# A change to a kernel

A Trainium2 kernel in raw Bass. Each change is traced through the code before it is run; then its result is given, and at the end why.

## The inputs

From the reference program:

~~~python
D_MODEL = 1024
BATCH = 1
SEQ = 256
DEPTH = 2
DEC_BATCH = 1
DEC_SEQ = 64
PAST_LEN = 512
CHUNK = 64
N_A_LAYERS = DEPTH // 2
N_B_LAYERS = DEPTH - N_A_LAYERS
N_DENSE = (DEPTH + 1) // 2
N_MOE = DEPTH // 2
GDN_HEADS = 8
GDN_DK = 128
GDN_DV = 128
GDN_QK_W = GDN_HEADS * GDN_DK
GDN_V_W = GDN_HEADS * GDN_DV
GDN_CONV_DIM = 2 * GDN_QK_W + GDN_V_W
GDN_IN_W = GDN_CONV_DIM + GDN_V_W + 2 * GDN_HEADS
CONV_W = 4
FOX_HEADS = 16
FOX_HEAD_DIM = D_MODEL // FOX_HEADS
FOX_W = FOX_HEADS * FOX_HEAD_DIM
KV_PROJ_W = 2 * FOX_W + FOX_HEADS
Q_BLOCK = 128
D_FF = 2816
N_EXPERTS = 8
TOP_K = 2
D_FF_EXPERT = 2816
NORM_EPS = 1e-6
kernel_name = "yoco_gdn_fox_stream_step"
~~~

The reference program's inputs, by name, type and shape:

~~~text
x_prompt: float32 [1, 256, 1024]
x_sample: float32 [1, 64, 1024]
c_prompt: float32 [1, 1024]
c_sample: float32 [1, 1024]
cache_k: float32 [1, 512, 16, 64]
cache_v: float32 [1, 512, 16, 64]
cache_logf: float32 [1, 512, 16]
state_delta: float32 [1, 1, 8, 128, 128]
state_conv: float32 [1, 1, 3, 3072]
ada_w: float32 [2, 1024, 6144]
ada_b: float32 [2, 6144]
pre_mix_g: float32 [2, 1024]
post_mix_g: float32 [2, 1024]
pre_ffn_g: float32 [2, 1024]
post_ffn_g: float32 [2, 1024]
gdn_w_in: float32 [1, 1024, 4112]
gdn_conv_w: float32 [1, 4, 3072]
gdn_a_log: float32 [1, 8]
gdn_dt_bias: float32 [1, 8]
gdn_o_gain: float32 [1, 128]
gdn_w_out: float32 [1, 1024, 1024]
kv_norm_g: float32 [1024]
kv_ada_w: float32 [1024, 2048]
kv_ada_b: float32 [2048]
kv_w: float32 [1024, 2064]
kv_b_f: float32 [16]
fox_w_q: float32 [1, 1024, 1024]
fox_w_o: float32 [1, 1024, 1024]
ffn_w_gate: float32 [1, 1024, 2816]
ffn_w_up: float32 [1, 1024, 2816]
ffn_w_down: float32 [1, 2816, 1024]
moe_router_w: float32 [1, 1024, 8]
moe_router_b: float32 [1, 8]
moe_w_gate: float32 [1, 8, 1024, 2816]
moe_w_up: float32 [1, 8, 1024, 2816]
moe_w_down: float32 [1, 8, 2816, 1024]
~~~

## The kernel

This version passes the check below. Parts that the changes do not touch are left out, as marked.

~~~python
import numpy as np
import concourse.bass as bass
import concourse.mybir as mybir
from concourse.alu_op_type import AluOpType as ALU
from contextlib import ExitStack
F32 = mybir.dt.float32
F32R = mybir.dt.float32r
I32 = mybir.dt.int32
U32 = mybir.dt.uint32
ACT = mybir.ActivationFunctionType
AX = mybir.AxisListType
P = 128
D = 1024
KT = D // P
TP, TS = 256, 64
# ... lines 16 to 21 stand in the diff
QKV_T = 3 * H
GDN_IN = 4 * D + 2 * H
CONV = 4
FH, FD = 16, 64
FF = 2816
FT = FF // P
NE = 8
EPS = 1e-6
# ... lines 30 to 44 left out
        self.sem, self.n = sem, 0
    def take(self, count):
        before = self.n
        self.n += count
        return before
class Serial:
    def __init__(self, sem):
        self.sem, self.n = sem, 0
    def on(self, eng):
        def run(ins):
            ins.then_inc(self.sem, 1)
            self.n += 1
            eng.wait_ge(self.sem, self.n)
        return run
def hbm_inputs(nc, arrays):
    return {name: nc.dram_tensor(f"in_{name}", a.shape, F32, kind="ExternalInput").ap() for name, a in arrays.items()}
def hbm_outputs(nc):
    out, order = {}, []
    shapes = {"y": (D,), "k": (FH, FD), "v": (FH, FD), "logf": (FH,)}
# ... lines 64 to 84 left out
def moe_parts(i, e, j):
# ... lines 86 to 90 left out
    return [(0, D, 2, down[:, 2 * (j - UP_SLABS):2 * (j - UP_SLABS) + 2, :])]
def slab_list(i):
# ... lines 93 to 99 left out
    full("w_in", i["gdn_w_in"][0], 0, 4 * D)
    full("w_out", i["gdn_w_out"][0], 0, D)
# ... lines 102 to 106 left out
    for c in range(0, D, 256):
# ... lines 108 to 126 left out
    before = {first["ffn_up"]: ADA_EARLY, first["kv_w"]: ADA_EARLY + 1}
# ... lines 128 to 137 left out
class Kernel:
    def __init__(self, nc, ctx, i, o):
# ... lines 140 to 152 left out
        self.ident = sb("ident", [P, P])
        self.eps = sb("eps", [P, 1])
        self.ones = sb("ones", [P, P])
# ... lines 156 to 159 left out
        self.coef = sb("coef", [P, KT, 2])
# ... lines 161 to 164 left out
        self.ps = [ctx.enter_context(nc.psum_tensor(f"bank{b}", [P, 512], F32)) for b in range(8)]
# ... lines 166 to 170 left out
        self.ada_read = self.sem("ada_read")
        self.ada_copied, self.ada_turned, self.ada_kept = self.sem("ada_copied"), self.sem("ada_turned"), self.sem("ada_kept")
        self.dve_chain = Serial(self.sem("dve_chain"))
        self.act_chain = Serial(self.sem("act_chain"))
        self.pool_chain = Serial(self.sem("pool_chain"))
        self.sig = {n: Signal(self.sem(f"mix_{n}")) for n in ("scaled", "added", "squared", "summed", "part", "logs", "root", "coef",
# ... lines 177 to 179 left out
        self.rstd = self.x_flat[:, KT * T:KT * T + T]
# ... lines 181 to 188 left out
        self.emptied, self.emptied_count = self.sem("emptied"), 0
        self.GAINS = {"pre_mix": 0, "post_mix": 16, "pre_ffn": 32, "post_ffn": 48, "kv": 64}
    def sb(self, name, shape, dt=F32):
        return self.ctx.enter_context(self.nc.sbuf_tensor(name, shape, dt))
    def sem(self, name):
        return self.ctx.enter_context(self.nc.semaphore(name))
# ... lines 195 to 284 left out
    def ada_pe(self, pe, count=1):
        for g, j, n in self.ada_unit("pe", count):
            if j < ADA_GROUP:
                self.ada_arrived(pe, n)
                if j == 0 and g:
                    pe.wait_ge(self.ada_kept, g)
                block, half = divmod(j, 2)
                for q in range(KT // 2):
                    last = pe.matmul(self.ada_banks(g)[0][32 * q:32 * q + 32, :],
                                     self.c_pad[:, half * (KT // 2) + q, C_AT - 2 * block:C_AT - 2 * block + 32],
                                     self.ada_tile(n)[:, q, :], start=(j == 0), stop=(j == ADA_GROUP - 1))
                last.then_inc(self.ada_read, 1)
            else:
                pe.wait_ge(self.ada_copied, g + 1)
                for q in range(4):
                    last = pe.matmul(self.ada_banks(g)[1][:, 8 * q:8 * q + 8], self.ada_rows[:, q * P:(q + 1) * P], self.ada_sum[:],
                                     start=True, stop=True)
                last.then_inc(self.ada_turned, 1)
# ... lines 303 to 307 left out
    def ada_dve(self, dve, count=1):
        for g, j, n in self.ada_unit("dve", count):
            if j == ADA_GROUP:
# ... lines 311 to 313 left out
                bias = self.vec_a[:, tiles].rearrange("p (j q) -> p q j", q=4).unsqueeze(3).to_broadcast([P, 4, 4, 2])
                got = self.ada_banks(g)[1][:, 0:32].rearrange("p (q j s) -> p q j s", q=4, j=4)
                dve.tensor_tensor(mod, got, bias, ALU.add).then_inc(self.ada_kept, 1)
    def first_pe(self, pe, n):
        part, j = divmod(n, ADA_GROUP // 2)
        block, half = FIRST_BLOCKS[n // 2], n % 2
        bank = (self.ps[0], self.ps[7])[part]
# ... lines 321 to 327 left out
        bank = (self.ps[0], self.ps[6])[part]
# ... lines 329 to 334 left out
    def first_dve(self, dve, part):
        dve.wait_ge((self.half_turned, self.ada_turned)[part], 1)
        bank, blocks = (self.ps[0], self.ps[6])[part], slice(part, 4, 2)
        mod = self.mod[:, 0:16, :].rearrange("p (j q) s -> p q j s", q=4)[:, :, blocks, :]
        bias = self.vec_a[:, 0:16].rearrange("p (j q) -> p q j", q=4)[:, :, blocks].unsqueeze(3).to_broadcast([P, 4, 2, 2])
# ... lines 340 to 342 left out
        pe.matmul(out, w_hi, x_hi, start=start, stop=False)
        pe.matmul(out, w_hi, x_lo, start=False, stop=False)
        return pe.matmul(out, w_lo, x_hi, start=False, stop=stop)
# ... lines 346 to 356 left out
SH_M, SC_M, GT_M, SH_F, SC_F, GT_F = range(6)
KV_MOD = N_ADA
def setup_phase(k):
    nc, i = k.nc, k.i
    x_tok = k.y_tok
    with nc.sbuf_tensor("row_squares", [P, D], F32) as row_squares, \
            nc.sbuf_tensor("rows_a", [112, P], F32) as rows_a, \
            nc.sbuf_tensor("rows_b", [89, P], F32) as rows_b, \
            nc.sbuf_tensor("conv_rows", [4 * QKV_T, 2, P], F32) as conv_rows, \
            nc.sbuf_tensor("block_masks", [P, 6, P], F32) as masks, \
            nc.sbuf_tensor("x_squares", [P, 3], F32) as ss, nc.sbuf_tensor("x_diag", [P, 3, P], F32) as diag, \
            nc.semaphore("rows_in") as rows_in, nc.semaphore("first_in") as first_in, nc.semaphore("x_root") as root, nc.semaphore("x_diag_ready") as diag_ready, \
            nc.semaphore("small_in") as small_in, nc.semaphore("const_ready") as const_ready, \
            nc.semaphore("turned") as turned, nc.semaphore("copied") as copied, \
            nc.semaphore("c_cleared") as cleared, nc.semaphore("c_ready") as cond_ready, nc.Block() as block:
# ... lines 372 to 406 left out
        for t, (t0, nt) in enumerate(TOKEN_TILES):
# ... lines 408 to 475 left out
        def _(act):
# ... lines 477 to 496 left out
            act.activation(ss[:], ss[:], ACT.Exp, scale=-0.5).then_inc(root, 1)
# ... lines 498 to 500 left out
        def _(dve):
# ... lines 502 to 517 left out
            dve.wait_ge(root, 1)
# ... lines 519 to 529 left out
class Renewal:
    def __init__(self, k, gain, scale, shift, halves=True, residual=True, router=False):
        self.k, self.gain, self.scale, self.shift, self.hi, self.lo = k, gain, scale, shift, None, None
        self.residual, self.rstd, self.router = residual, k.rstd, router
        self.renewed, self.renewed0 = k.sig["lo"].sem, k.sig["lo"].take(KT // 2 - 1) if router else None
        self.k_coef = k.coef_next if residual else k.coef
        take = {n: s.take for n, s in k.sig.items()}
        self.one_by_one = 1 if halves else 0
        self.n_act = KT if halves else KT - 1
        self.coef0, self.times0 = take["coef"](1), take["times"](KT // 2 + self.one_by_one)
# ... lines 540 to 550 left out
        sig = self.k.sig
# ... lines 552 to 557 left out
    def scale_act(self, act, kt):
        k, sig = self.k, self.k.sig
        act.wait_ge(sig["times"].sem, self.timed(kt))
        for s, (c0, n) in enumerate(STREAMS):
            last = act.activation(k.yT[:, kt, c0:c0 + n], k.yT[:, kt, c0:c0 + n], ACT.Identity,
                                  scale=self.k_coef[:, kt, s:s + 1], bias=self.shift[:, kt, s:s + 1])
        last.then_inc(sig["by_act"].sem, 1)
    def scale_dve(self, dve, kt):
        k, sig = self.k, self.k.sig
# ... lines 567 to 571 left out
    def times(self, dve, j):
        k = self.k
        if j < self.one_by_one:
            for kt in (2 * j, 2 * j + 1):
                dve.tensor_tensor(k.yT[:, kt, :], k.xT[:, kt, :], k.rstd, ALU.mult).then_inc(k.sig["times"].sem, 1)
            return
        rstd = k.rstd.unsqueeze(1).to_broadcast([P, 2, T])
        dve.tensor_tensor(two(k.yT, j), two(k.xT, j), rstd, ALU.mult).then_inc(k.sig["times"].sem, 1)
    def coefs(self, dve):
        k = self.k
        k.dve_chain.on(dve)(dve.tensor_scalar(self.k_coef[:], self.scale, 1.0, None, ALU.add))
        dve.tensor_tensor(self.k_coef[:], self.k_coef[:], self.gain.unsqueeze(2).to_broadcast([P, KT, 2]), ALU.mult).then_inc(k.sig["coef"].sem, 1)
        if self.router:
            dve.wait_ge(k.sig["coef"].sem, self.coef0 + 1)
            for s in range(2):
                dve.tensor_tensor(k.router_by_coef[:, :, s, :], k.w_router[:], self.k_coef[:, :, s:s + 1].to_broadcast([P, KT, NE]), ALU.mult)
    def renew(self, dve, run, j):
        ins = add_grown(self.k, dve, slice(2 * j, 2 * j + 2))
# ... lines 590 to 597 left out
    def early_act(self, act):
        act.wait_ge(self.k.sig["coef"].sem, self.coef0 + 1)
        for kt in range(self.n_act):
            self.scale_act(act, kt)
    def early_dve(self, dve):
# ... lines 603 to 605 left out
        dve.wait_ge(self.k.sig["coef"].sem, self.coef0 + 1)
        for kt in range(self.n_act, KT):
            self.scale_dve(dve, kt)
    def act(self, act):
        k, sig = self.k, self.k.sig
        act.wait_ge(sig["coef"].sem, self.coef0 + 1)
# ... lines 612 to 624 left out
            if kt > 1:
                high(kt - 1)
        high(KT - 1)
    def dve(self, dve):
        k, sig = self.k, self.k.sig
        run = k.dve_chain.on(dve)
        def low(kt):
            if self.hi is not None:
# ... lines 633 to 639 stand in the diff
        run(grown_by(k, dve, slice(4, 6)))
        self.renew(dve, run, 2)
        low(1)
        self.times(dve, 2)
        low(2)
        run(grown_by(k, dve, slice(6, 8)))
        self.renew(dve, run, 3)
        self.times(dve, 3)
        low(3)
        dve.wait_ge(sig["coef"].sem, self.coef0 + 1)
# ... lines 650 to 655 left out
def grown_by(k, eng, tiles):
    n = tiles.stop - tiles.start
    inv = k.squares[:, 2, :].unsqueeze(1).to_broadcast([P, n, T])
    return eng.tensor_tensor(k.yT[:, tiles, :], k.yT[:, tiles, :], inv, ALU.mult)
def add_grown(k, eng, tiles):
    return eng.tensor_tensor(k.xT[:, tiles, :], k.xT[:, tiles, :], k.yT[:, tiles, :], ALU.add)
def add_residual(k, eng, run, tiles):
    run(grown_by(k, eng, tiles))
    return add_grown(k, eng, tiles)
# ... lines 665 to 675 left out
    def dve(self, dve):
        for kt in range(KT):
            dve.wait_ge(self.k.sig["hi"].sem, self.hi0 + kt + 1)
            dve.tensor_tensor(self.lo[:, kt, :], self.src[:, kt, :], self.hi[:, kt, :], ALU.subtract).then_inc(self.k.sig["lo"].sem, 1)
def mixed_phase(k, n0, n_slabs, n_k, x_hi, x_lo, gate, gain, sums, renewal, row_out=None, modulation=False):
    nc, sig = k.nc, k.sig
    groups = n_slabs // len(n_k)
# ... lines 683 to 695 stand in the diff
        @block.sync
        def _(sp):
            if row_out is not None:
                sp.wait_ge(k.stores[0], k.n_store[0])
            last = k.at(n0 + n_slabs - 1)
            k.load_through(sp, last + (AHEAD + 2 if modulation else RAW))
            if row_out is not None:
                sp.wait_ge(sig["copied"].sem, copied0 + QKV_T // 4)
                for q in range(QKV_T // 4):
                    for s in range(2):
                        rows = slice(32 * (q % 4) + 3 * s, 32 * (q % 4) + 3 * s + 3)
                        k.store(sp, 0, k.o["conv"][s][0, 0][:, 512 * q:512 * q + 512], row_out[rows, q // 4, :])
            if modulation:
                k.load_through(sp, last + AHEAD + ADA_GROUP)
            if row_out is not None:
                sp.wait_ge(k.stores[0], k.n_store[0])
        @block.tensor
        def _(pe):
# ... lines 714 to 723 stand in the diff
            def begin_modulation(s, step):
# ... lines 725 to 746 stand in the diff
                bank = k.ps[t % 6]
                if t == KT - 2:
                    act.wait_ge(sig["part"].sem, part0 + 1)
                else:
                    act.wait_ge(k.split_read, n0 + (t // 2 + 1) * len(n_k))
                if t >= 3:
                    act.wait_ge(sig["summed"].sem, summed0 + t - 2)
                if t == 0:
                    act.wait_ge(sig["old"].sem, old0 + 2 * KT - 1)
                act.activation(y_sum if t == 0 else k.squares[:, t % 2, :], bank[:, 0:T], ACT.Square).then_inc(sig["squared"].sem, 1)
                for s, (c0, n) in enumerate(STREAMS):
                    last = act.activation(k.yT[:, t, c0:c0 + n], bank[:, c0:c0 + n], ACT.Copy, scale=k.coef[:, t, s:s + 1])
                last.then_inc(emptied, 1)
                if t >= 3:
                    act.wait_ge(sig["grown"].sem, grown0 + t - 2)
                into = grown_sum if t == 0 else grown[t % 2]
                for s, (c0, n) in enumerate(STREAMS):
                    last = act.activation(into[:, c0:c0 + n], bank[:, c0:c0 + n], ACT.Square, scale=k.coef[:, t, s:s + 1])
                last.then_inc(emptied, 1)
            k.ahead_hi(act, n0 + AHEAD - 1)
            act.preload_act_table_set(LOG_EXP)
            for kt in range(KT):
                act.activation(k.yT[:, kt, :] if kt else old_sum, k.xT[:, kt, :], ACT.Square).then_inc(sig["old"].sem, 1)
            act.wait_ge(sig["coef"].sem, coef0 + 1)
            for s in range(n_slabs):
                if s >= 1 and s % len(n_k) == 0:
                    stats(2 * (s // len(n_k)) - 2)
                    stats(2 * (s // len(n_k)) - 1)
# ... lines 775 to 787 stand in the diff
            def sum_up(t):
                if 1 <= t < KT - 1:
                    dve.wait_ge(sig["squared"].sem, squared0 + t + 1)
                    if t >= 2:
                        dve.wait_ge(sig["summed"].sem, summed0 + t - 1)
                    dve.tensor_tensor(y_sum, y_sum, k.squares[:, t % 2, :], ALU.add).then_inc(sig["summed"].sem, 1)
                dve.wait_ge(emptied, emptied0 + 2 * t + 1)
                if t == 0:
                    dve.tensor_tensor(cross_sum, k.yT[:, t, :], k.xT[:, t, :], ALU.mult).then_inc(sig["crossed"].sem, 1)
                else:
                    dve.wait_ge(sig["crossed"].sem, crossed0 + t)
                    run(dve.tensor_tensor(cross, k.yT[:, t, :], k.xT[:, t, :], ALU.mult))
                    dve.tensor_tensor(cross_sum, cross_sum, cross, ALU.add).then_inc(sig["crossed"].sem, 1)
                if t:
                    dve.wait_ge(emptied, emptied0 + 2 * t + 2)
                    if t >= 2:
                        dve.wait_ge(sig["grown"].sem, grown0 + t - 1)
                    dve.tensor_tensor(grown_sum, grown_sum, grown[t % 2], ALU.add).then_inc(sig["grown"].sem, 1)
            renewal.coefs(dve)
            dve.tensor_tensor(k.coef[:], gate, gain.unsqueeze(2).to_broadcast([P, KT, 2]), ALU.mult).then_inc(sig["coef"].sem, 1)
            for s in range(n_slabs):
                if s >= 1 and s % len(n_k) == 0:
                    sum_up(2 * (s // len(n_k)) - 2)
                    sum_up(2 * (s // len(n_k)) - 1)
                if s < n_slabs - 1 or modulation:
                    k.ahead_lo(dve, n0 + s + AHEAD)
                if s == 0 and row_out is not None:
                    for q in range(QKV_T // 4):
                        rows = slice(32 * (q % 4), 32 * (q % 4) + 6)
                        dve.tensor_copy(row_out[rows, q // 4, :], k.ps[6 + q // 4][rows, :]).then_inc(sig["copied"].sem, 1)
                if s == 0:
                    for kt in range(1, KT):
                        dve.wait_ge(sig["old"].sem, old0 + KT + kt - 1)
# ... lines 821 to 835 stand in the diff
        m = n0 + s
        pe.wait_ge(k.raw_split, m + 1)
        w_hi, w_lo = (k.half_view(half, 256, n_k[g]) for half in k.halves_of(m))
        if g == 0:
            bank_free(2 * group)
            bank_free(2 * group + 1)
        if x_ready is not None and s == 0:
            high_ready, low_ready = x_ready
            cs = (slice(0, P), slice(P, 2 * P))
            for kt in range(n_k[0]):
                high_ready(kt)
                for half in range(2):
                    pe.matmul(banks[half][:, 0:T], w_hi[:, kt, cs[half]], x_hi[:, kt, :], start=(kt == 0), stop=False)
                    pe.matmul(banks[half][:, 0:T], w_lo[:, kt, cs[half]], x_hi[:, kt, :], start=False, stop=False)
                low_ready(kt)
                for half in range(2):
                    last = pe.matmul(banks[half][:, 0:T], w_hi[:, kt, cs[half]], x_lo[:, kt, :], start=False, stop=(kt == sum(n_k) - 1))
                    if aside is not None:
                        aside(s, n_k[0] * half + kt)
            last.then_inc(k.split_read, 1)
            continue
        steps = [(half, q) for half in range(2) for q in range(n_k[g])]
        for half, q in steps:
            tile, kt, c = 2 * group + half, sum(n_k[:g]) + q, slice(half * P, (half + 1) * P)
            last = k.three(pe, banks[tile % len(banks)][:, 0:T], w_hi[:, q, c], w_lo[:, q, c], x_hi[:, kt, :],
                           x_lo[:, kt, :], start=(kt == 0), stop=(kt == sum(n_k) - 1))
            if half_done is not None and s == n_slabs - 1 and half == 0 and q == n_k[g] - 1:
                last.then_inc(half_done, 1)
            if aside is not None:
                aside(s, n_k[g] * half + q)
        last.then_inc(k.split_read, 1)
def modulated(k, pe):
    def after(s, step):
        if s == 1 and step == 2 * KT - 1:
            k.ada_pe(pe, 1)
    return after
def conv_phase(k, h32, h_hi, h_lo, qkv, z_silu, last_rows, lnb, g):
    nc, n0, n_slabs = k.nc, k.first["w_in"], 16
    scale, shift = k.mod_tiles(0, SC_M), k.mod_tiles(0, SH_M)
# ... lines 875 to 877 left out
    with nc.sbuf_tensor("xp", [P, 4, T + 6], F32) as xp, nc.sbuf_tensor("conv_acc", [P, 2, T + 3], F32) as acc, \
            nc.semaphore("z_ready") as z_ready, \
            nc.semaphore("xp_ready") as xp_ready, nc.semaphore("xp_ctx") as xp_ctx, nc.semaphore("conv_done") as conv_done, \
            nc.semaphore("conv_step") as conv_step, nc.semaphore("silu_done") as silu_done, \
            nc.semaphore("rows_kept") as rows_kept, nc.sbuf_tensor("gate_a", [P, 2, GC], F32) as ta, \
            nc.semaphore("ba_done") as ba_done, nc.semaphore("a_ready") as a_ready, nc.semaphore("exp_ready") as exp_ready, \
# ... lines 884 to 895 left out
        def _(pe):
            def bank_free(tile):
# ... lines 898 to 901 left out
            def gate_products(s, step):
                if not GATES_AT <= s < GATES_AT + 2:
                    return
                n = 2 * KT * (s - GATES_AT) + step
# ... lines 906 to 912 left out
                else:
                    part = group - 2
                    rows, hs = slice(TS * part, TS * part + TS), slice(4 * part, 4 * part + 4)
# ... lines 916 to 918 left out
            def beside(s, step):
                if s == 0 and step == KT:
                    k.first_pe(pe, ADA_GROUP - 1)
                if s == 0 and step == KT + 2:
# ... lines 923 to 926 left out
            dense_tiles(k, pe, n0, n_slabs, [KT], h_hi, h_lo, k.ps[0:6], bank_free,
                        (lambda kt: pe.wait_ge(hi_done, hi0 + kt + 1) if kt else pe.wait_ge(lo_done, lo0 + 1), lambda kt: pe.wait_ge(lo_done, lo0 + kt + 1)), aside=beside)
# ... lines 929 to 931 left out
        def _(act):
# ... lines 933 to 956 left out
            for s in range(n_slabs):
# ... lines 958 to 964 left out
                if s == GATES_AT + 3:
# ... lines 966 to 971 left out
                    act.activation(ta[:].rearrange("p a j -> p (a j)"), ta[:].rearrange("p a j -> p (a j)"), ACT.Ln, bias=1.0).then_inc(exp_ready, 1)
# ... lines 973 to 1036 left out
def unit_phase(k, qkv):
    nc, pieces = k.nc, 2 * H * T // 512
    flat = qkv[:, 0:2 * H, :].rearrange("p t n -> p (t n)")
    sig = k.sig
# ... lines 1041 to 1043 left out
    root, root0 = sig["root"].sem, sig["root"].take(pieces)
    with nc.sbuf_tensor("unit_sq", [P, 4, 512], F32) as sq, nc.sbuf_tensor("unit_inv", [P, pieces, 512], F32) as inv, \
# ... lines 1046 to 1051 left out
        def _(act):
            act.preload_act_table_set(LOG_EXP)
            for j in range(pieces):
                act.wait_ge(summed, summed0 + j + 1)
                act.activation(inv[:, j, :], k.ps[1 + j % 4][:], ACT.Ln, bias=k.eps[:]).then_inc(logs, 1)
            for j in range(pieces):
                act.wait_ge(logs, logs0 + j + 1)
                act.activation(inv[:, j, :], inv[:, j, :], ACT.Exp, scale=-0.5).then_inc(root, 1)
            k.ada_act(act, 5)
        @block.tensor
        def _(pe):
            for j in range(pieces):
# ... lines 1064 to 1066 left out
                pe.matmul(k.ps[1 + j % 4][:], k.ones[:], sq[:, j % 4, :], start=True, stop=True).then_inc(summed, 1)
            k.ada_pe(pe, 5)
        @block.vector
        def _(dve):
# ... lines 1071 to 1075 left out
            for j in range(pieces):
                dve.wait_ge(root, root0 + j + 1)
# ... lines 1078 to 1081 left out
def delta_phase(k, qkv, lnb, g, oT, z_silu, hi, lo, last_rows):
    nc, i, o = k.nc, k.i, k.o
    HALF = P // 2
    scratch = k.raw[:].rearrange("p a n -> p (a n)")
# ... lines 1086 to 1088 left out
    with ExitStack() as mem:
        def sb(name, shape):
            return mem.enter_context(nc.sbuf_tensor(name, shape, F32))
        def sem(name):
            return mem.enter_context(nc.semaphore(name))
# ... lines 1094 to 1117 left out
        sig = k.sig
# ... lines 1119 to 1122 left out
        root, root0 = sig["root"].sem, sig["root"].take(5)
# ... lines 1124 to 1130 left out
        S = 2
# ... lines 1132 to 1137 left out
        sum_bank = (b[2], b[3], b[4], b[3], b[4])
# ... lines 1139 to 1147 left out
        both = (lower, upper)
# ... lines 1149 to 1157 left out
        def by64(bank, nh=H):
# ... lines 1159 to 1188 left out
        def _(pe):
# ... lines 1190 to 1366 left out
            def norm_sum(n):
# ... lines 1368 to 1371 left out
                pe.matmul(sum_bank[n][:], k.ones[:], sq[n], start=True, stop=True).then_inc(summed, 1)
# ... lines 1373 to 1393 left out
        def _(dve):
            run = k.dve_chain.on(dve)
            def decays(u):
                if u:
                    dve.wait_ge(rows_done, u)
                if u < S:
                    dve.tensor_tensor(ug.rearrange("p (h n) -> p h n", h=H), k.tri_incl[:].unsqueeze(1).to_broadcast([P, H, P]),
                                      g[:, H * u:H * u + H].unsqueeze(2).to_broadcast([P, H, P]), ALU.mult).then_inc(ug_ready, 1)
# ... lines 1402 to 1447 left out
            def first(u):
                dve.wait_ge(diag_ready, u + 1)
                nh = heads_of[u]
                dve.tensor_tensor(y[u], lt[u], k.masks[:, 0, :].unsqueeze(1).to_broadcast([P, nh, HALF]), ALU.mult).then_inc(y0_ready, 1)
# ... lines 1452 to 1490 left out
            for j, (n, u) in enumerate(steps):
# ... lines 1492 to 1495 left out
                dve.tensor_tensor(w[u], by64(p_bank(j), nh), k.masks[:, n, :].unsqueeze(1).to_broadcast([P, nh, HALF]), ALU.mult).then_inc(w_ready, 1)
# ... lines 1497 to 1514 left out
            def normed(n):
                dve.wait_ge(root, root0 + n + 1)
# ... lines 1517 to 1564 left out
        def _(act):
            def exps(u):
# ... lines 1567 to 1585 left out
                act.activation(tail[:, u, 0:heads_of[u]], tail[:, u, 0:heads_of[u]], ACT.Exp).then_inc(tail_ready, 1)
# ... lines 1587 to 1600 left out
            act.activation(gcol[:], b[7][:, 0:GC], ACT.Exp).then_inc(gcol_exp, 1)
# ... lines 1602 to 1641 left out
            def invert(n):
                act.wait_ge(summed, summed0 + n + 1)
                act.activation(inverse[n], sum_bank[n][:], ACT.Ln, scale=1.0 / DK, bias=k.eps[:]).then_inc(logs, 1)
                act.wait_ge(logs, logs0 + n + 1)
                act.activation(inverse[n], inverse[n], ACT.Exp, scale=-0.5).then_inc(root, 1)
# ... lines 1647 to 1669 left out
def copy_phase(k, n0, n_slabs, n_k, x_hi, x_lo, dst, scale=1.0, renewal=None, rows=None, caches=None, modulation=False):
    nc = k.nc
    groups = n_slabs // len(n_k)
    emptied, emptied0 = k.emptied, k.emptied_count
    k.emptied_count += 2 * groups
    with nc.Block() as block:
# ... lines 1676 to 1680 left out
                rows.far_bias.load(sp, 0, 2, rows.far_bias.first)
                rows.store(sp, "v", rows.v_new)
            k.load_through(sp, k.at(n0 + n_slabs - 1) + RAW)
            if rows is not None:
                rows.sp(sp)
        @block.tensor
        def _(pe):
            def bank_free(tile):
                if tile >= 6:
                    pe.wait_ge(emptied, emptied0 + tile - 5)
            if modulation:
                k.ada_pe(pe, 1)
            dense_tiles(k, pe, n0, n_slabs, n_k, x_hi, x_lo, k.ps[0:6], bank_free,
                        None if renewal is None else (lambda kt: renewal.high_ready(pe, kt), lambda kt: renewal.ready(pe, kt)),
                        aside=modulated(k, pe) if modulation else rows.turns(pe) if rows is not None else None)
        @block.scalar
        def _(act):
            def finish(group):
                act.wait_ge(k.split_read, n0 + (group + 1) * len(n_k))
                for t in (2 * group, 2 * group + 1):
                    act.activation(dst[:, t, :], k.ps[t % 6][:, 0:T], ACT.Copy, scale=scale).then_inc(emptied, 1)
            if renewal is not None:
                renewal.act(act)
            k.ahead_hi(act, n0 + AHEAD - 1)
            for s in range(n_slabs):
                if s >= 1 and s % len(n_k) == 0:
                    finish(s // len(n_k) - 1)
# ... lines 1708 to 1730 left out
def ffn_up_phase(k, h_hi, h_lo, a_hi, a_lo, renewal):
    nc, n0, n_slabs = k.nc, k.first["ffn_up"], FT
    with nc.sbuf_tensor("gate_silu", [P, 2, T], F32) as gs, \
            nc.semaphore("gate_ready") as gate_ready, nc.semaphore("a_ready") as a_ready, \
            nc.semaphore("a_hi_ready") as hi_ready, nc.semaphore("a_lo_ready") as lo_ready, nc.Block() as block:
        a32 = (k.rstd, k.y_flat[:, KT * T:KT * T + T])
        @block.sync
        def _(sp):
            k.load_through(sp, k.at(n0 + n_slabs - 1) + RAW)
        @block.tensor
        def _(pe):
            def bank_free(tile):
                if tile >= 6:
                    pe.wait_ge(a_ready, (tile - 6) // 2 + 1)
            k.ada_pe(pe, 1)
            dense_tiles(k, pe, n0, n_slabs, [KT], h_hi, h_lo, k.ps[0:6], bank_free,
                        (lambda kt: renewal.high_ready(pe, kt), lambda kt: renewal.ready(pe, kt)), aside=modulated(k, pe))
        @block.scalar
        def _(act):
            def silu(f):
                act.wait_ge(k.split_read, n0 + f + 1)
                if f >= 2:
                    act.wait_ge(a_ready, f - 1)
                act.activation(gs[:, f % 2, :], k.ps[2 * f % 6][:, 0:T], ACT.Silu).then_inc(gate_ready, 1)
            def high(f):
                act.wait_ge(a_ready, f + 1)
# ... lines 1757 to 1792 left out
def value_phase(k, h_hi, h_lo, h32, v_new, logf, past_logf, neg_rows, neg_far, past_k, k_past_t, caches_in, query):
    nc, n0, n_slabs = k.nc, k.first["kv_w2"], 4
    emptied, emptied0 = k.emptied, k.emptied_count
    k.emptied_count += n_slabs
    with nc.sbuf_tensor("lf_t", [P, 3, FH], F32) as lt, \
            nc.semaphore("lf_done") as lf_done, nc.semaphore("lf_pre") as pre, nc.semaphore("lf_ln") as ln_ready, \
            nc.semaphore("lf_ready") as ready, nc.semaphore("sums_done") as sums_done, nc.semaphore("sums_kept") as sums_kept, \
# ... lines 1800 to 1802 left out
        wide = k.squares[:].rearrange("p a n -> p (a n)")[:, 0:7 * P].rearrange("p (t n) -> p t n", n=P)
# ... lines 1804 to 1818 left out
        def _(pe):
            def rows(out, tiles, j):
                n = tiles[j][1]
                for q in range(j + 1):
                    src, nk = tiles[q]
                    rhs = k.tri_incl[0:nk, 0:n] if q == j else k.ones[0:nk, 0:n]
# ... lines 1825 to 1850 left out
            for s in range(n_slabs):
                m = n0 + s
                pe.wait_ge(k.raw_split, m + 1)
                if s >= 2:
                    pe.wait_ge(emptied, emptied0 + s - 1)
                w_hi = k.slab_view(k.w_hi, m % SPL, 0, 256, KT, 256)
                w_lo = k.slab_view(k.w_lo, m % SPL, 0, 256, KT, 256)
                for t, (t0, nt) in enumerate(TOKEN_TILES):
                    for kt in range(KT):
                        x_hi, x_lo = h_hi[:, kt, t0:t0 + nt], h_lo[:, kt, t0:t0 + nt]
# ... lines 1861 to 1864 left out
                        step = t * KT + kt
# ... lines 1866 to 1875 left out
        def _(act):
            run = k.act_chain.on(act)
            def finish(s):
# ... lines 1879 to 1881 left out
                last.then_inc(emptied, 1)
            k.ahead_hi(act, n0 + AHEAD - 1)
            for s in range(n_slabs):
# ... lines 1885 to 1887 left out
                if s == 1:
# ... lines 1889 to 1891 left out
                    act.activation(lt[:], lt[:], ACT.Ln, bias=1.0).then_inc(ln_ready, 1)
# ... lines 1893 to 1931 left out
class FarBias:
# ... lines 1933 to 1938 left out
    def load(self, sp, p0, p1, arrived):
# ... lines 1940 to 1942 left out
        for part, rs in enumerate((slice(0, FD), slice(FD, P))):
            sp.dma_start(self.space[rs, c0:c0 + p1 - p0, :],
                         self.far[part, p0:p1, :].unsqueeze(0).to_broadcast([FD, p1 - p0, PAST])).then_inc(arrived, 16)
# ... lines 1946 to 1950 left out
class KeyRows:
# ... lines 1952 to 1955 left out
    def pe(self, pe, n):
        t, half = divmod(n, 2)
        t0, nt = TOKEN_TILES[t]
# ... lines 1959 to 1989 left out
def attention_phase(k, qT, k_new, k_past, v_new, v_past, caches_in, neg_rows, far_bias, mask, o_hi, o_lo, slots, cleared_in, n_next):
    nc = k.nc
    with ExitStack() as mem:
        def sb(name, shape):
            return mem.enter_context(nc.sbuf_tensor(name, shape, F32))
        def sem(name):
            return mem.enter_context(nc.semaphore(name))
        sc, zero, zeroed = sb("scores", [P, 3, SCORES]), sb("zero_row", [P, D]), sem("zeroed")
# ... lines 1998 to 2012 left out
        def _(sp):
# ... lines 2014 to 2017 left out
            sp.dma_start(slots.rearrange("(n p) d -> p n d", p=P),
                         zero[:].unsqueeze(1).to_broadcast([P, NE * SLOTS // P, D])).then_inc(cleared_in, 16)
# ... lines 2020 to 2024 left out
        def _(pe):
# ... lines 2026 to 2046 left out
            def turn(p):
# ... lines 2048 to 2054 left out
                pe.transpose(b[5][0:TS, 3 * P:4 * P], s[:, C_NEW:C_PAST], k.ident[:]).then_inc(turned, 1)
# ... lines 2056 to 2189 left out
        run, mask = self.k.pool_chain.on(pool), self.mask
        run(pool.memset(self.v_new[TS:P, 2, :], 0.0))
        run(pool.memset(mask[:], 0.0))
        run(pool.affine_select(out=mask[:, P:2 * P], in_=mask[:, P:2 * P], compare_op=ALU.is_ge, fill=MASKED, base=0,
                               pattern=[[-1, P]], channel_multiplier=1))
# ... lines 2195 to 2199 left out
def moe_phase(k, mem, renewal, h32, h_tok, row, w, idx_f, idx, rounds, slots, scattered_in, y_in, final, gates_ready):
    nc, i = k.nc, k.i
    n0 = k.first["moe"]
    def sb(name, shape, dt=F32):
        return mem.enter_context(nc.sbuf_tensor(name, shape, dt))
# ... lines 2205 to 2213 left out
    with ExitStack() as sems:
        def sem(name):
            return sems.enter_context(nc.semaphore(name))
# ... lines 2217 to 2230 left out
        side_turned, side_turned0 = k.sig["part"].sem, k.sig["part"].take(1)
        side_kept, side_kept0 = k.sig["crossed"].sem, k.sig["crossed"].take(2)
# ... lines 2233 to 2243 left out
        both = ((slice(0, 2), P), (slice(2, 3), TS))
# ... lines 2245 to 2266 left out
        def _(pool):
# ... lines 2268 to 2279 left out
            def hold(n):
                pool.tensor_tensor(spare[:, n:n + 1], k.eps[:], k.eps[:], ALU.add).then_inc(held, 1)
# ... lines 2282 to 2350 left out
        def _(pe):
# ... lines 2352 to 2380 left out
            def turn_rows(src, n):
                t, half = divmod(n, 2)
                t0, nt = TOKEN_TILES[t]
# ... lines 2384 to 2435 left out
            def run_round(r):
# ... lines 2437 to 2482 left out
                for t, (t0, nt) in enumerate(TOKEN_TILES):
                    for n in range(2):
# ... lines 2485 to 2490 left out
                        pe.matmul(bank, last_t[:, t0:t0 + nt], out[:, LAST % 2, c], start=(t < 2), stop=True).then_inc(told, 1)
# ... lines 2492 to 2494 left out
        def _(act):
# ... lines 2496 to 2509 left out
            act.activation(w[:, :, 1:2], w[:, :, 1:2], ACT.Exp).then_inc(exp_ready, 1)
# ... lines 2511 to 2546 left out
            def scale(r, t, by):
                nt = TOKEN_TILES[t][1]
                act.wait_ge(y_in[t], r * 32 + 32)
                act.activation(k.y_tok[0:nt, t, :], k.y_tok[0:nt, t, :], ACT.Copy, scale=by[0:nt, t, 0:1]).then_inc(scaled, 1)
# ... lines 2551 to 2731 left out
class Final:
# ... lines 2733 to 2735 left out
        self.scaled0, self.whole0, self.root0 = (k.sig[n].take(c) for n, c in (("scaled", 3), ("added", 3), ("root", 3)))
# ... lines 2737 to 2742 left out
    def act(self, act):
        k, sums, root = self.k, self.sums, self.k.sig["root"].sem
        run = k.act_chain.on(act)
        def inverse(t):
            nt = TOKEN_TILES[t][1]
            run(act.activation(sums[0:nt, t:t + 1], sums[0:nt, t:t + 1], ACT.Ln, scale=1.0 / D, bias=k.eps[0:nt]))
            act.activation(sums[0:nt, t:t + 1], sums[0:nt, t:t + 1], ACT.Exp, scale=-0.5).then_inc(root, 1)
# ... lines 2750 to 2761 left out
    def dve(self, dve, gate, banks):
# ... lines 2763 to 2772 left out
        def row(t):
            nt = TOKEN_TILES[t][1]
            dve.wait_ge(k.sig["root"].sem, self.root0 + t + 1)
# ... lines 2776 to 2793 left out
        for t, (t0, nt) in enumerate(TOKEN_TILES):
# ... lines 2795 to 2797 left out
def build(nc, i, o):
    ctx = ExitStack()
    with ctx:
        k = Kernel(nc, ctx, i, o)
        squares = ctx.enter_context(ExitStack())
        k.squares = squares.enter_context(nc.sbuf_tensor("squares", [P, 3, T], F32))
# ... lines 2804 to 2819 left out
        def parts(stack, name, tiles=KT):
            return tuple(stack.enter_context(nc.sbuf_tensor(f"{name}_{part}", [P, tiles, T], F32R)) for part in ("hi", "lo"))
        with ExitStack() as gdn:
            def sb(name, shape, dt=F32):
                return gdn.enter_context(nc.sbuf_tensor(name, shape, dt))
            with nc.sbuf_tensor("z_silu", [P, H, T], F32) as z_silu:
# ... lines 2826 to 2828 left out
            with nc.sbuf_tensor("qkv", [P, QKV_T, T], F32) as qkv:
# ... lines 2830 to 2833 left out
            with nc.sbuf_tensor("lnb", [P, GC], F32) as lnb, nc.sbuf_tensor("g", [P, GC], F32) as g:
# ... lines 2835 to 2854 left out
        with ExitStack() as s:
# ... lines 2856 to 2861 left out
            mixed_phase(k, k.first["ffn_down"], 12, [8, 8, 6], a_hi, a_lo, k.mod_tiles(0, GT_F), k.gain("post_ffn", 0),
                        s.enter_context(nc.sbuf_tensor("ffn_sums", [P, 6, T], F32)), to_kv, modulation=True)
        slots = nc.dram_tensor("slot_rows_far", (NE * SLOTS, D), F32).ap()
        with ExitStack() as s:
            def sb(name, shape, dt=F32):
                return s.enter_context(nc.sbuf_tensor(name, shape, dt))
# ... lines 2868 to 2898 left out
        with ExitStack() as s:
            def sb(name, shape, dt=F32):
                return s.enter_context(nc.sbuf_tensor(name, shape, dt))
# ... lines 2902 to 2917 left out
~~~

## The check

Each version is built for the chip and then run in the instruction-level simulator with its race detector on. The run must end, and the outputs must be finite and agree with the reference within bounds. A version can fail by a data race, a semaphore race, a deadlock, NaN or inf, wrong values, a read of memory that it has not written, or a refusal by the build. The simulator fills memory that was never written with NaN and refuses most reads of bytes that still belong to an earlier tile.

## Change 1, to the kernel above

~~~diff
--- before.py
+++ after.py
@@ -16,6 +16,7 @@
 T = TP + TS
 STREAMS = ((0, TP), (TP, TS))
 TOKEN_TILES = ((0, 128), (128, 128), (256, 64))
+COLUMN_AT = (0, P, T - P)
 PAST = 512
 H, DK = 8, 128
 GC = 2 * H + H // 2
@@ -633,7 +634,6 @@
                 dve.wait_ge(sig["hi"].sem, self.hi0 + kt + 1)
                 dve.tensor_tensor(self.lo[:, kt, :], k.yT[:, kt, :], self.hi[:, kt, :], ALU.subtract).then_inc(sig["lo"].sem, 1)
         self.times(dve, 0)
-        run(grown_by(k, dve, slice(2, 4)))
         low(0)
         self.renew(dve, run, 1)
         self.times(dve, 1)
@@ -683,13 +683,17 @@
     emptied, emptied0 = k.emptied, k.emptied_count
     k.emptied_count += 2 * KT
     take = {n: sig[n].take for n in sig}
-    coef0, root0 = take["coef"](1), take["root"](2)
+    coef0, root0 = take["coef"](1), take["root"](5)
     squared0 = take["squared"](KT)
     summed0, crossed0, grown0, old0 = take["summed"](KT - 2), take["crossed"](KT + 1), take["grown"](KT - 1), take["old"](2 * KT - 1)
-    part0 = take["part"](3)
+    part0 = take["part"](5)
     copied0 = take["copied"](QKV_T // 4) if row_out is not None else 0
     y_sum, r_y = k.squares[:, 2, :], k.squares[:, 2, :]
-    sum_bank, cross_bank, grown_bank, old_bank = (k.ps[b][:, 0:T] for b in (7, 6, 2, 3))
+    scratch = k.squares[:, 0:2, :].rearrange("p a n -> p (a n)")
+    spread = scratch[:, 0:3 * P].rearrange("p (t n) -> p t n", n=P)
+    r_col, mean_col = (scratch[:, 3 * P + 3 * n:3 * P + 3 * n + 3] for n in range(2))
+    sum_col, old_col, cross_col, grown_col = k.ps[7][:, 0:3], k.ps[6][:, 0:3], k.ps[6][:, 3:6], k.ps[6][:, 6:9]
+    row_banks = (k.ps[2][:, 0:T], k.ps[3][:, 0:T])
     with nc.Block() as block:
         cross_sum, grown_sum, old_sum, cross = (sums[:, n, 0:T] for n in range(4))
         grown = (sums[:, 4, 0:T], sums[:, 5, 0:T])
@@ -714,10 +718,15 @@
             def bank_free(tile):
                 if tile >= 6:
                     pe.wait_ge(emptied, emptied0 + 2 * (tile - 5))
-            def old_sums():
-                pe.wait_ge(sig["old"].sem, old0 + 2 * KT - 1)
-                pe.wait_ge(emptied, emptied0 + 2 * 4)
-                pe.matmul(old_bank, k.ones[:], old_sum, start=True, stop=True)
+            def column_sums(col, parts):
+                for t, t0 in enumerate(COLUMN_AT):
+                    for n, part in enumerate(parts):
+                        last = pe.matmul(col[:, t:t + 1], part[:, t0:t0 + P], k.ones[:, 0:1], start=(n == 0), stop=(n == len(parts) - 1))
+                return last
+            def spread_rows(n):
+                for t, t0 in enumerate(COLUMN_AT):
+                    last = pe.matmul(row_banks[n][:, t0:t0 + P], spread[:, t, :], k.ident[:], start=True, stop=True)
+                last.then_inc(sig["part"].sem, 1)
             def modulate(count):
                 if modulation:
                     k.ada_pe(pe, count)
@@ -725,22 +734,24 @@
                 if modulation and s == n_slabs - 1 and step == n_k[-1] - 1:
                     pe.wait_ge(emptied, emptied0 + 2 * 5)
                     modulate(2)
-            def aside(s, step):
-                if s == n_slabs - 1 and step == n_k[-1]:
-                    old_sums()
-                begin_modulation(s, step)
-            dense_tiles(k, pe, n0, n_slabs, n_k, x_hi, x_lo, k.ps[0:6], bank_free, half_done=sig["part"].sem, aside=aside)
+            dense_tiles(k, pe, n0, n_slabs, n_k, x_hi, x_lo, k.ps[0:6], bank_free, half_done=sig["part"].sem, aside=begin_modulation)
             modulate(1)
             pe.wait_ge(sig["summed"].sem, summed0 + KT - 2)
-            pe.matmul(sum_bank, k.ones[:], y_sum, start=True, stop=False)
             pe.wait_ge(sig["squared"].sem, squared0 + KT)
-            pe.matmul(sum_bank, k.ones[:], k.squares[:, (KT - 1) % 2, :], start=False, stop=True).then_inc(sig["part"].sem, 1)
+            column_sums(sum_col, (y_sum, k.squares[:, (KT - 1) % 2, :])).then_inc(sig["part"].sem, 1)
             modulate(1)
+            pe.wait_ge(sig["root"].sem, root0 + 1)
+            spread_rows(0)
+            pe.wait_ge(sig["old"].sem, old0 + 2 * KT - 1)
+            column_sums(old_col, (old_sum,))
             pe.wait_ge(sig["crossed"].sem, crossed0 + KT)
-            pe.matmul(cross_bank, k.ones[:], cross_sum, start=True, stop=True)
+            column_sums(cross_col, (cross_sum,))
             pe.wait_ge(sig["grown"].sem, grown0 + KT - 1)
-            pe.matmul(grown_bank, k.ones[:], grown_sum, start=True, stop=True).then_inc(sig["part"].sem, 1)
-            modulate(3)
+            column_sums(grown_col, (grown_sum,)).then_inc(sig["part"].sem, 1)
+            modulate(1)
+            pe.wait_ge(sig["root"].sem, root0 + 4)
+            spread_rows(1)
+            modulate(1)
         @block.scalar
         def _(act):
             def stats(t):
@@ -775,13 +786,19 @@
                 k.ahead_hi(act, n0 + s + AHEAD)
             stats(KT - 2)
             stats(KT - 1)
-            run = k.act_chain.on(act)
+            def spread_log(col):
+                act.activation(spread, col.unsqueeze(2).to_broadcast([P, 3, P]), ACT.Ln, scale=1.0 / D,
+                               bias=k.eps[:]).then_inc(sig["root"].sem, 1)
             act.wait_ge(sig["part"].sem, part0 + 2)
-            run(act.activation(r_y, sum_bank, ACT.Ln, scale=1.0 / D, bias=k.eps[:]))
-            act.activation(r_y, r_y, ACT.Exp, scale=-0.5).then_inc(sig["root"].sem, 1)
+            spread_log(sum_col)
+            act.wait_ge(sig["root"].sem, root0 + 1)
+            act.activation(r_col, spread[:, :, 0], ACT.Exp, scale=-0.5).then_inc(sig["root"].sem, 1)
+            act.wait_ge(sig["part"].sem, part0 + 3)
+            act.activation(r_y, row_banks[0], ACT.Exp, scale=-0.5).then_inc(sig["root"].sem, 1)
             act.wait_ge(sig["crossed"].sem, crossed0 + KT + 1)
-            run(act.activation(k.rstd, cross, ACT.Ln, scale=1.0 / D, bias=k.eps[:]))
-            act.activation(k.rstd, k.rstd, ACT.Exp, scale=-0.5).then_inc(sig["root"].sem, 1)
+            spread_log(mean_col)
+            act.wait_ge(sig["part"].sem, part0 + 5)
+            act.activation(k.rstd, row_banks[1], ACT.Exp, scale=-0.5).then_inc(sig["root"].sem, 1)
         @block.vector
         def _(dve):
             run = k.dve_chain.on(dve)
@@ -821,15 +838,17 @@
                         dve.tensor_tensor(old_sum, old_sum, k.yT[:, kt, :], ALU.add).then_inc(sig["old"].sem, 1)
             sum_up(KT - 2)
             sum_up(KT - 1)
-            dve.wait_ge(sig["root"].sem, root0 + 1)
-            grown_by(k, dve, slice(0, 2))
-            dve.wait_ge(sig["part"].sem, part0 + 3)
-            run(dve.tensor_tensor(cross, grown_bank, r_y, ALU.mult))
-            run(dve.scalar_tensor_tensor(cross, cross_bank, 2.0, cross, ALU.mult, ALU.add))
-            run(dve.tensor_tensor(cross, cross, r_y, ALU.mult))
-            run(dve.tensor_tensor(cross, cross, old_bank, ALU.add))
-            dve.tensor_scalar(cross, cross, 0.0, None, ALU.max).then_inc(sig["crossed"].sem, 1)
-            run(add_grown(k, dve, slice(0, 2)))
+            dve.wait_ge(sig["root"].sem, root0 + 2)
+            dve.wait_ge(sig["part"].sem, part0 + 4)
+            run(dve.tensor_tensor(mean_col, grown_col, r_col, ALU.mult))
+            run(dve.scalar_tensor_tensor(mean_col, cross_col, 2.0, mean_col, ALU.mult, ALU.add))
+            run(dve.tensor_tensor(mean_col, mean_col, r_col, ALU.mult))
+            run(dve.tensor_tensor(mean_col, mean_col, old_col, ALU.add))
+            dve.tensor_scalar(mean_col, mean_col, 0.0, None, ALU.max).then_inc(sig["crossed"].sem, 1)
+            dve.wait_ge(sig["root"].sem, root0 + 3)
+            run(grown_by(k, dve, slice(0, 2)))
+            add_grown(k, dve, slice(0, 2))
+            run(grown_by(k, dve, slice(2, 4)))
 def dense_tiles(k, pe, n0, n_slabs, n_k, x_hi, x_lo, banks, bank_free, x_ready=None, aside=None, half_done=None):
     for s in range(n_slabs):
         group, g = divmod(s, len(n_k))
~~~

### Trace

1. Hunks in order.
 - `COLUMN_AT = (0, P, T - P)` is (0, 128, 192).
 - `Renewal.dve` loses `run(grown_by(k, dve, slice(2, 4)))`.
 - The setup of `mixed_phase` takes 5 `root` and 5 `part`. It lays `spread`, `r_col` and `mean_col` over `k.squares[:, 0:2, :]`, puts column sums in banks 7 and 6, and row banks in 2 and 3.
 - PE: `old_sums` goes, `column_sums` and `spread_rows` arrive. `aside` becomes `begin_modulation`. The matmul tail and its `modulate` calls are rewritten.
 - ACT: logs into `spread`, then exponents, those for `r_y` and `k.rstd` from PSUM.
 - DVE: a chain on [P, 3] columns, then tiles 0:2 and 2:4 are grown.

2. Do shapes and indices hold? `scratch` has 2·320 = 640 columns. `spread` is 0..383, `r_col` 384..386, `mean_col` 387..389. Column tiles read 0..127, 128..255 and 192..319, all inside 320. In `spread_rows` the product against `ident` gives row m, column n = `spread[n, t, m]`, the value of token t0+n on every partition. Columns 192..255 are written twice with the same token's value. Shapes and meaning agree.

3. Does a `start` wipe a partial sum? `column_sums(sum_col, ...)` finishes both parts for t=0 before t=1 starts. Old, cross and grown sums are single matmuls in columns 0:3, 3:6 and 6:9 of bank 6. The Trainium skill's PSUM page says a first matmul clears bits over the bank but not data, so finished columns survive.

4. Is `scratch` free when ACT first writes it? PE waits for `summed0 + KT - 2` (DVE has read slot 0 for t=6) and `squared0 + KT`, then reads slot 1 and `y_sum`. ACT writes only after `part0 + 2`, the increment on those matmuls. Covered.

5. Semaphore values. `part`: half_done 1, sum columns 2, `spread_rows(0)` 3, grown columns 4, `spread_rows(1)` 5. `root`: log 1, `r_col` 2, `r_y` 3, second log 4, `rstd` 5. Every wait names one of these. The second log overwrites `spread` only after ACT saw `part0 + 3`, so the PE's reads are finished. `r_y` is written after the same wait, when `y_sum` was already consumed. `mean_col` is complete at `crossed0 + KT + 1`. The ring of waits among ACT, PE and DVE closes here without a cycle.

6. Are banks 2 and 3 empty for `spread_rows`? PE waits for `summed`, whose last increment on DVE follows `sum_up(2)` to `sum_up(5)`, each with a wait on `emptied`. Tiles 2 and 3 are drained. Operands: each DVE instruction has at most one PSUM tensor input (`grown_col`, `cross_col`, `old_col`), which the PSUM page allows.

7. Moved growth: `grown_by(2:4)` now runs at the end of the mixed phase under `run`, after `r_y` at `root0 + 3`. `self.renew(dve, run, 1)` reads it in the next block. `add_grown(0:2)` precedes that waited instruction on DVE, whose queue the PSUM page calls strict FIFO; `times(0)` follows in a later block. No fault is seen.

8. Do the `modulate` counts agree? Removed: 2 in `begin_modulation`, 1, 1, and `modulate(3)`, a total of 7. New: 2 + 1 + 1 + 1 + 1 = 6. One unit is missing from each mixed phase with modulation.

9. What is a unit? In `ada_pe`, j < `ADA_GROUP` multiplies one slab, and j = `ADA_GROUP` waits for `ada_copied` and turns the group. `ADA_GROUP` itself is unprinted. However, `first_dve` handles four blocks in two parts and `block, half = divmod(j, 2)` gives two slabs per block, so it is 8 and a group has 9 units. `ffn_up_phase` adds `k.ada_pe(pe, 1)` and one unit from `modulated` at s=1, step 15; a `copy_phase` with modulation does likewise. Formerly 7 + 2 = 9, exactly one group, with the turn at s=1. Now 6 + 2 = 8.

10. Could the seventh unit have been spare? The ACT and DVE parts of `mixed_phase` hold no `ada_act` or `ada_dve`, so the turn (which needs `ada_copied` for its group) belongs in the next phase. With 8 units, `ada_pe(pe, 1)` in the FFN phase is j=6 and the unit at s=1 is j=7. The PE issues no turn there, so `ada_turned` lacks its increment of 1.

11. Who waits? `ada_dve` acts at j = `ADA_GROUP` on bank `[1]`, which the turn writes. Its calls and exact wait lie in left-out lines, but `first_dve` shows the pattern with `dve.wait_ge(... self.ada_turned ...)`. `GT_F` is needed by the FFN-down mixed phase, so the group must be kept by the FFN phase. DVE there waits for a turn that the PE does not issue in that phase. If the DVE wait stands in that FFN block, the block cannot end.

12. Could something else show first? The half finished at s=1 may also leave the accumulator bank exposed: the wait for `emptied0 + 2 * 5` suggests bank 4, and tile 4 at s=2 writes bank 4 with nothing printed on the PE that waits for ACT's copy. That is a possible race before the stall. It depends on `ada_banks` and ACT's order of work, both left out, and ACT blocked on `ada_read` may itself hold back the next slab's split.

13. Weighing: the new statistics path closes on its waits. The lost unit is not made up in any printed line, and leaves the consumers of the modulation group one PE step short. A stall is the most probable outcome, a race on the accumulator bank the second. The forecast is a hang.

Verdict before the run: it deadlocks (chance of passing: 10 in 100).

### Result

The version failed with a data race.

~~~text
PsumBankConflict: PSUM bank conflict (core 0): Activation READ(bank4) and the earlier PE WRITE(bank4) both use PSUM bank 4, partitions 0-31, and nothing orders them: the earlier instruction is PE instruction #2334 and engine Activation is only synchronized with PE instructions through #2331.
Prior Instruction I-4630 :  PE Matmult out=[dt.float32@bank4_set:[[512, 128], [1, 320]]] in=[dt.float32r@h_ffn0_hi_set:[[2560, 128], [1, 320]], dt.float32r@w_lo_main_set+2048:[[6144, 128], [1, 128]]] start_tensor_calc=False stop_tensor_calc=False tile_size=(128, 128) tile_position=(0, 0) 
Current Instruction I-5692 : ACT Activation wait:S[ada_read]>=48 out=[dt.float32@squares_set:[[960, 128], [1, 512]]] in=[dt.float32@bank4_set:[[512, 128], [1, 512]], 0, 1, 0] func=ActivationFunctionType.Copy  update:S[ada_copied]++1
~~~

## Trying a fix

Steps 8, 9 and 12 found it. `ada_read>=48` is satisfied through PE #2331, likely the eighth slab's last product at s=1; #2334 is then the third product of tile 4 in bank 4, unordered with the ACT copy. The missing seventh unit must return to `mixed_phase`.

~~~diff
--- before.py
+++ after.py
@@ -752,5 +752,5 @@
             pe.wait_ge(sig["root"].sem, root0 + 4)
             spread_rows(1)
-            modulate(1)
+            modulate(2)
         @block.scalar
         def _(act):
~~~

The units become 2 + 1 + 1 + 1 + 2 = 7, so the FFN phase again finishes the group with its first unit and turns it at s=1. That turn waits for `ada_copied` before tile 4 reaches bank 4. The extra unit follows all statistics matmuls, so it holds back no wait of ACT or DVE. The remaining risk is a hidden fault in the moved growth of tiles 2:4, should a left-out renewal path grow them too. Chance of passing: 82 in 100.

The patched version passed the check.

The run confirms that one more unit in `mixed_phase` removes the conflict; the patched version was not run on a chip. It cures the fault and keeps the new statistics path. "must return to `mixed_phase`" is too strong: a place in the FFN phase that lets the turn at j = 8 precede tile 4 would serve too. The same line serves every modulated mixed phase, so a following `copy_phase` needs no second edit. The pass speaks against the second growth of tiles 2:4 that the forecast feared, since growing them twice would give wrong values. The count of units rests on `ADA_GROUP` being 8 and on a modulated mixed phase before this FFN phase; that constant and that call are left out, and the message and the pass agree with both.

## Why change 1 failed

The deciding rule is in the Trainium skill's PSUM page: a TensorE write against a ScalarE read in one bank and quadrant at the same time raises `PSUM_COLLISION`. Before the change, `pe.wait_ge(self.ada_copied, g + 1)` in the turn at s = 1 held the PE until the copy had read the bank; `bank_free` waits only for `tile >= 6`. Tile 4's first matmul also starts a new sum, so it can overwrite the finished modulation sums before they are copied.

The trace in hindsight. Steps 8 to 10 found the missing unit and placed it correctly. Step 12 then named the exact pair, but step 13 ranked it below a stall. Step 11 rested on "If the DVE wait stands in that FFN block", whereas for the race, once bank 4 is taken for the accumulator as step 12 did (`ada_banks` and ACT's order of work are left out), printed lines show with the count of step 10 that the turn that carries the wait on `ada_copied` had moved past s = 1. Step 11's tie of this group to `GT_F` is also unsupported: 48 reads are six groups of eight, while `GT_F`, the sixth chunk of eight tiles, would fall in the third group of sixteen if groups run in order, and that order is not printed.

The half that step 12 says is finished at s=1 is the slab j = 7, which has `stop=(j == ADA_GROUP - 1)`, so the sums are complete then and Activation may read at once. Its idea that the blocked Activation holds back the split is refuted by the message for this slab.

Step 7 holds, though not by FIFO order alone, which the Trainium skill's Vector page says does not make a read-after-write safe: the waited `grown_by` on tiles 2:4 stands between `add_grown` and `times(0)`, and that page reports that a semaphore or one intervening DVE op removes the stale read.

Whether the stall would have followed is not run. The patched version restores the turn to s = 1, so the deficit behind it is gone there.

To carry over. When a change alters how many units of interleaved work a phase runs, renumber the units in the next phase and list which waits moved. A unit whose wait also guards a bank against later matmuls must still precede them, or another wait must order those matmuls after the read of the bank.
